# A change to a kernel

A Trainium2 kernel in Tile. Each change is traced through the code before it is run; then its result is given, and at the end why.

## The inputs

From the reference program:

~~~python
D_MODEL = 1024
BATCH = 1
SEQ = 2048
DEPTH = 1
DEC_BATCH = 1
DEC_SEQ = 64
PAST_LEN = 4096
CHUNK = 64
QBLK = 128
SB_HEADS = 8
SB_HEAD_DIM = 128
SB_WIDTH = SB_HEADS * SB_HEAD_DIM
POOL_WINDOWS = (2, 4, 8, 16)
POOL_GROUPS = len(POOL_WINDOWS)
POOL_WIDTH = D_MODEL
POOL_GROUP_DIM = POOL_WIDTH // POOL_GROUPS
POOL_BUF = max(POOL_WINDOWS) - 1
IN_COLS = 4 * SB_WIDTH + 2 * POOL_WIDTH + 2 * D_MODEL
EPS = 1e-6
kernel_name = "stickbreak_pool_gated_hybrid_step"
_drawn_inputs = setup_inputs
def setup_inputs(seed: int = 0) -> dict:
    key = jax.random.key(seed)
    ks = jax.random.split(key, 13)
    f = jnp.float32
    nrm = lambda k, s, sc: jax.random.normal(k, s, f) * sc
    return {
        "x_prompt": nrm(ks[0], (BATCH, SEQ, D_MODEL), 1.0),
        "x_sample": nrm(ks[1], (DEC_BATCH, DEC_SEQ, D_MODEL), 1.0),
        "cache_k": nrm(ks[2], (DEPTH, DEC_BATCH, PAST_LEN, SB_HEADS, SB_HEAD_DIM), 1.0),
        "cache_v": nrm(ks[3], (DEPTH, DEC_BATCH, PAST_LEN, SB_HEADS, SB_HEAD_DIM), 1.0),
        "state_pool": nrm(ks[4], (DEPTH, DEC_BATCH, POOL_BUF, POOL_WIDTH), 1.0),
        "norm_g": 1.0 + nrm(ks[5], (DEPTH, D_MODEL), 0.05),
        "w_in": nrm(ks[6], (DEPTH, D_MODEL, IN_COLS), D_MODEL ** -0.5),
        "w_pool": nrm(ks[7], (DEPTH, POOL_GROUPS, POOL_GROUP_DIM, POOL_GROUP_DIM), POOL_GROUP_DIM ** -0.5),
        "pool_scale": 1.0 + nrm(ks[8], (DEPTH, POOL_WIDTH), 0.1),
        "w_br_a": nrm(ks[9], (DEPTH, SB_WIDTH, D_MODEL), SB_WIDTH ** -0.5),
        "w_br_b": nrm(ks[10], (DEPTH, POOL_WIDTH, D_MODEL), POOL_WIDTH ** -0.5),
        "w_out": nrm(ks[11], (DEPTH, D_MODEL, D_MODEL), D_MODEL ** -0.5),
        "final_g": 1.0 + nrm(ks[12], (D_MODEL,), 0.05),
    }
def setup_inputs(seed=0):
    import zlib
    import numpy as np
    out = dict(_drawn_inputs(seed))
    spreads = {}
    factors = {'cache_k': 5.235}
    for name, (base, spread) in spreads.items():
        noise = np.random.default_rng([zlib.crc32(name.encode()), seed]).standard_normal(out[name].shape)
        drawn = base * np.exp(spread * noise) if base else spread * noise
        out[name] = __import__('jax').numpy.asarray(drawn.astype(out[name].dtype))
    for name, factor in factors.items():
        out[name] = (out[name] * factor).astype(out[name].dtype)
    return out
~~~

## The kernel

This version passes the check below. Parts that the changes do not touch are left out, as marked.

~~~python
from contextlib import ExitStack
import concourse.bass as bass
import concourse.tile as tile
from concourse import bass_utils, mybir
from concourse.masks import make_identity
from concourse._compat import with_exitstack
F32 = mybir.dt.float32
F32R = mybir.dt.float32r
AF = mybir.ActivationFunctionType
ALU = mybir.AluOpType
PSUM = bass.MemoryType.PSUM
DRAM = bass.MemoryType.DRAM
P = 128
D = 1024
# ... lines 15 to 17 left out
SEQ = 2048
DEC = 64
PAST = 4096
RA = SEQ // 2 + DEC
RB = SEQ // 2
R = SEQ + DEC
WINDOWS = (2, 4, 8, 16)
BUF = 15
EPS = 1e-6
# ... lines 27 to 33 left out
NR = 352
WFORMS = ("b11", "b21", "t2", "t1", "t3", "b22", "t4")
# ... lines 36 to 42 left out
):
    nc = tc.nc
    xp, xs = x_prompt[0], x_sample[0]
    yp, ys = y_prompt[0], y_sample[0]
# ... lines 47 to 50 left out
    dram = ctx.enter_context(tc.tile_pool(name="dram", bufs=1, space=DRAM))
# ... lines 52 to 56 left out
    m_d = dram.tile([D, R], F32, name="m_d")
    tw_d = dram.tile([3, 4, D // 2, D // 2], F32, name="tw_d")
# ... lines 59 to 63 left out
    def split(hi, lo, src, eng=None):
        if eng == "v":
            nc.vector.tensor_copy(hi, src)
        else:
            nc.scalar.copy(hi, src)
        (nc.gpsimd if eng == "g" else nc.vector).tensor_tensor(lo, src, hi.bitcast(F32), op=ALU.subtract)
    def rsqrt_of_mean(out, ss, tmp):
        v = tmp[0]
        nc.vector.tensor_scalar(v, ss, 1.0 / D, EPS, op0=ALU.mult, op1=ALU.add)
        nc.scalar.activation(tmp[1], v, AF.Sqrt)
        nc.vector.reciprocal(out, tmp[1])
        nc.vector.tensor_tensor(tmp[1], out, out, op=ALU.mult)
        nc.vector.tensor_tensor(tmp[1], tmp[1], v, op=ALU.mult)
        nc.vector.tensor_scalar(tmp[1], tmp[1], -0.5, 1.5, op0=ALU.mult, op1=ALU.add)
        nc.vector.tensor_tensor(out, out, tmp[1], op=ALU.mult)
# ... lines 79 to 84 left out
    waiting = []
    def mm_ns(n):
        return max(107.0, n * 0.4167)
    def defer(delay, fn):
        waiting.append((clock[0] + delay, fn))
# ... lines 90 to 116 left out
    with ExitStack() as front:
        pool = front.enter_context(tc.tile_pool(name="front", bufs=1, side="left"))
        psum = front.enter_context(tc.tile_pool(name="fpsum", bufs=2, space=PSUM))
        sidex = ExitStack()
        side = sidex.enter_context(tc.tile_pool(name="side", bufs=1, side="right"))
        attx = ExitStack()
        attp = attx.enter_context(tc.tile_pool(name="attp", bufs=1, side="right"))
# ... lines 124 to 139 left out
        def square_sum(c, b, m, xt):
            jk = attp.tile([P, 528], F32, name="jk", tag="be", bufs=8)
            acc = pool.tile([P, 1], F32, name="acc", tag="acc", bufs=4)
            nc.scalar.activation(jk[0:m, 0:512], xt[0:m, 0:512], AF.Square,
                                 accum_out=ss[0:m, c:c + 1] if b == 0 else acc[0:m])
# ... lines 145 to 148 left out
        def load_x(half, i, b, t):
            src, m = row_tile(half, i)
            nc.sync.dma_start(t[0:m, 0:512], src[:, b * 512:(b + 1) * 512])
            return m
        def norm_gain():
            g = []
            for b in range(2):
                g.append(attp.tile([P, 528], F32, name="g_bc", tag="be", bufs=8))
# ... lines 157 to 177 left out
        def prepare_x0(i0, i1):
            for i in range(i0, i1):
                m = DEC if i == 8 else P
                if 4 <= i < 8:
                    both = attp.tile([P, 2, 512], F32, name="xt2", tag="v", bufs=4)
                for b in range(2):
                    if i < 4:
                        xt = attp.tile([P, 512], F32, name="xt", tag=("khi", "klo")[b], bufs=4)
                    elif i < 8:
                        xt = both[:, b]
                    else:
                        xt = stage("xt")
# ... lines 190 to 202 left out
        def stats1():
            for i in range(8):
                for b in range(2):
                    xt = stage("xs")
# ... lines 207 to 210 left out
        def build_h1(i0, i1):
            gain = norm_gain()
            for i in range(i0, i1):
                for b in range(2):
                    xt = attp.tile([P, 528], F32, name="xb", tag="be", bufs=8)
# ... lines 216 to 218 left out
        def load_w(src, kts, width, eng=None):
# ... lines 220 to 223 left out
            for k in range(0, kts, step):
                raw = pool.tile([P, step, width], F32, name="raw", tag="raw", bufs=3)
# ... lines 226 to 228 left out
        def proj(groups, slabs, eng=None):
            ws = [load_w(win[:, col:col + P], KT, P, eng) for col, _ in slabs]
            for g, (c0, n) in enumerate(groups):
                for (whi, wlo), (_, evac) in zip(ws, slabs):
                    ps = psum.tile([P, 512], F32, name="pj")
# ... lines 234 to 258 left out
        def pool_group(half, gi):
            w = WINDOWS[gi]
            groups = groups_of(half)
            parts, gates = {}, {}
            wraw = pool.tile([P, 2, 256], F32, name="wraw", tag="raw", bufs=3)
# ... lines 264 to 267 left out
            def pooled(hi, lo, t0, n, ext, start):
                cur, width = ext, 1
                while width < w:
                    nxt = side.tile([P, 528], F32, name=f"s{2 * width}")
# ... lines 272 to 284 left out
            def evac_u(s):
                c = gi * 2 + s
                def evac(g, c0, n, ps):
# ... lines 288 to 291 left out
                    last = g == len(groups) - 1
# ... lines 293 to 309 left out
                    if s == 1:
                        for t in range(2):
                            row, r0 = (gi * 2 + t) * P, half * RA + c0
                            gates[t, g] = attp.tile([P, 528], F32, name="gbl", tag="be", bufs=8)
# ... lines 314 to 389 left out
        def head_proj(half, hd, fine=False):
# ... lines 391 to 446 left out
            def evac_g(g, c0, n, ps):
# ... lines 448 to 454 left out
                nc.vector.tensor_tensor(t, ps[:, 0:npr], t, op=ALU.mult)
                if npr < n:
                    t = side.tile([P, P], F32, name="gsm", tag="sgs", bufs=2)
                    nc.scalar.activation(t[:, 0:DEC], ps[:, npr:n], AF.Sigmoid)
                    nc.vector.tensor_tensor(t[:, 0:DEC], ps[:, npr:n], t[:, 0:DEC], op=ALU.mult)
                    nc.sync.dma_start(sg_d[hd], t[:, 0:DEC])
            if fine:
                yield from proj(FINE_B if half else FINE_A, [(OFF_K + col, evac_k), (OFF_V + col, evac_v)], "g")
            else:
                yield from proj(groups, [(OFF_K + col, evac_k)])
                yield from proj(groups, [(OFF_V + col, evac_v)])
            yield from proj(groups, [(OFF_Q + col, evac_q)])
            yield from proj(groups, [(OFF_GA + col, evac_g)])
            heads[half, hd] = out
        def strictly_causal(t, fill):
            nc.gpsimd.affine_select(out=t, in_=t, compare_op=ALU.is_gt, fill=fill, base=0,
                                    pattern=[[-1, P]], channel_multiplier=1)
        def weights_of_block(z, off, carry, diag=False, be=None):
            if be is None:
                be = attp.tile([P, 528], F32, name="be", tag="be", bufs=8)
# ... lines 475 to 477 left out
            if carry is None:
# ... lines 479 to 485 left out
            nc.vector.tensor_tensor_scan(rev, rev, rev, 1.0, op0=ALU.mult, op1=ALU.bypass)
            nxt = attp.tile([P, 1], F32, name="carry", tag="carry", bufs=10)
            nc.gpsimd.tensor_copy(nxt, om[:, off:off + 1])
            nc.vector.tensor_tensor(be[:, off:512], be[:, off:512], om[:, off + 1:513], op=ALU.mult)
            return be, nxt
# ... lines 491 to 493 left out
        class Stream:
            def __init__(self, half):
# ... lines 496 to 501 left out
                self.split = {}
# ... lines 503 to 506 left out
            def scores(self, n):
# ... lines 508 to 510 left out
                for cc in range(2 * self.half - 1, -1, -1):
                    if cc in out["k"]:
                        continue
                    for kind, chunk in (("k", kchunk), ("v", vchunk)):
                        raw = attp.tile([P, 512], F32, name=f"{kind}back", tag=f"{kind}raw", bufs=2)
                        nc.sync.dma_start(raw, kvd[kind, hd, cc])
                        out[kind][cc] = chunk()
                        split(*out[kind][cc], raw, "g")
# ... lines 519 to 523 left out
                qs = slice(i * P, (i + 1) * P)
# ... lines 525 to 530 left out
            def transposes(self, n):
# ... lines 532 to 537 left out
                ahi, alo = self.split[n] = split_weights()
                s = slice(i0 * P, 512)
                split(ahi[:, s], alo[:, s], tr[:, s])
                return 109.0 * (4 - i0)
            def products(self, n):
                hd, qb, c, j = self.units[n]
                vhi, vlo = heads[self.half, hd]["v"][c]
                ahi, alo = self.split.pop(n)
                first, last = c == qb and j == 0, c == 0 and j == 3
                if first:
                    self.acc = psum.tile([P, 512], F32, name="att")
                s = slice(j * P if c == qb else 0, 512)
                js = slice(j * P, (j + 1) * P)
                nc.tensor.matmul(self.acc[:, s], vhi[:, js], ahi[:, s], start=first, stop=False)
                nc.tensor.matmul(self.acc[:, s], vlo[:, js], ahi[:, s], start=False, stop=False)
                nc.tensor.matmul(self.acc[:, s], vhi[:, js], alo[:, s], start=False, stop=last)
                if last:
                    o = outgoing("ao")
                    nc.scalar.copy(o, self.acc)
                    nc.gpsimd.tensor_tensor(o, o, heads[self.half, hd]["g"][qb][:, 0:512], op=ALU.mult)
                    r0 = self.half * RA + (qb - 2 * self.half) * 512
                    nc.sync.dma_start(aT_d[hd * P:(hd + 1) * P, r0:r0 + 512], o)
                return 3 * mm_ns(512 - s.start)
            def steps(self, hd):
                end = len(self.units)
                while self.n < end + 5 and (hd is None or (self.n < end and self.units[self.n][0] == hd)):
                    n = self.n
                    self.n += 1
                    if n < end:
                        yield self.scores(n)
                    if 0 <= n - 4 < end:
                        yield self.transposes(n - 4)
                    if 0 <= n - 5 < end:
                        yield self.products(n - 5)
        def sample_stream():
# ... lines 573 to 576 left out
            def keys(n):
                hp, c = units[n]
                hs = slice(2 * hp, 2 * hp + 2)
                ks = [kchunk(), kchunk()]
                if c == NEW:
# ... lines 582 to 588 left out
                    q2 = [attp.tile([P, 2, P], F32R, name=nm, bufs=1) for nm in ("q2", "q2h")]
                    nc.gpsimd.memset(q2[1].bitcast(F32), 0.0)
                    for hh in range(2):
                        cs = slice(hh * DEC, (hh + 1) * DEC)
                        cl = slice(P - DEC - hh * DEC, P - hh * DEC)
                        split(q2[0][:, hh, cs], q2[0][:, hh, cl], t[:, 0, hh, :], "v")
                        nc.vector.tensor_copy(q2[1][:, hh, cs], t[:, 0, hh, :])
                        split(ks[hh][0][:, 0:DEC], ks[hh][1][:, 0:DEC], t[:, 1, hh, :], "v")
                    qs[hp] = q2
                    st[n] = ks
                    yield 1.0
                    return
                raws = []
                for e in range(2):
                    raw = attp.tile([P, 2, 2 * P], F32, name="kraw", bufs=2)
                    r0 = c * 512 + e * 256
                    nc.sync.dma_start(raw, ck[r0:r0 + 256, hs, :].rearrange("(j p) h d -> p j (h d)", p=P))
                    raws.append(raw)
                for hh in range(2):
# ... lines 608 to 611 left out
                    split(ks[hh][0], ks[hh][1], tr)
                    yield 436.0
                st[n] = ks
            def scores(n):
                hp, c = units[n]
                hs = slice(2 * hp, 2 * hp + 2)
# ... lines 618 to 622 left out
                be = attp.tile([P, 528], F32, name="be", tag="be", bufs=8)
                for hh in range(2):
# ... lines 625 to 630 left out
                    own = slice(hh * DEC, (hh + 1) * DEC)
                    nc.scalar.copy(be[own, off:512], z[P - DEC - hh * DEC:P - hh * DEC, off:512])
                    nc.vector.tensor_tensor(be[own, off:512], z[own, off:512], be[own, off:512], op=ALU.add)
                be, carry[0] = weights_of_block(be, off, None if new else carry[0], be=be)
                vs = []
                for e in range(1 if new else 2):
                    raw = attp.tile([P, 2, 2 * P], F32, name="vraw", bufs=2)
                    v = attp.tile([P, 2, 2, 2, P], F32R, name="v2", tag="v", bufs=4)
                    rv = raw.rearrange("p j (h d) -> p j h d", h=2)
                    if new:
                        for hh in range(2):
                            nc.sync.dma_start(raw[0:DEC, 0, hh * P:(hh + 1) * P], sv_d[2 * hp + hh])
                        split(v[0:DEC, 0, :, 0, :], v[0:DEC, 0, :, 1, :], rv[0:DEC, 0])
                    else:
                        r0 = c * 512 + e * 256
                        nc.sync.dma_start(raw, cv[r0:r0 + 256, hs, :].rearrange("(j p) h d -> p j (h d)", p=P))
                        split(v[:, :, :, 0, :], v[:, :, :, 1, :], rv)
                    vs.append(v)
                st[n] = (be, off, vs)
                return 4 * mm_ns(m) + (107 if new else 0)
            def transposes(n):
# ... lines 652 to 659 left out
                split(a[0:m, 0:nt, :, 0, :], a[0:m, 0:nt, :, 1, :],
# ... lines 661 to 663 left out
            def products(n):
                hp, c = units[n]
                a, vs, m, nt = st.pop(n)
                if c == NEW:
                    accs[0] = psum.tile([P, 512], F32, name="att")
                acc = accs[0]
                for j in range(nt):
                    for hh in range(2):
                        nc.tensor.matmul(acc[:, hh * 256:(hh + 1) * 256],
# ... lines 673 to 675 left out
                if c == 0:
                    parts = []
                    for hh in range(2):
                        o = side.tile([P, P], F32, name="as", tag="sgs", bufs=2)
                        nc.scalar.copy(o, acc[:, hh * 256:hh * 256 + P])
                        nc.vector.tensor_tensor(o, acc[:, hh * 256 + P:(hh + 1) * 256], o, op=ALU.add)
                        parts.append(o)
                    def done():
# ... lines 684 to 687 left out
                        nc.vector.tensor_tensor(o2[:, 0:P], tr[:, 0:P], gs[hp].rearrange("p h q -> p (h q)"),
                                                op=ALU.mult)
                        for hh in range(2):
                            k = 2 * hp + hh
                            nc.sync.dma_start(aT_d[k * P:(k + 1) * P, 1024:RA], o2[:, hh * DEC:(hh + 1) * DEC])
                        return 109.0
                    defer(3000, done)
                return nt * 2 * mm_ns(256)
            end = len(units)
            for n in range(-1, end + 2):
                if n + 1 < end:
                    yield from keys(n + 1)
                if 0 <= n < end:
                    yield scores(n)
                if 0 <= n - 1 < end:
                    yield transposes(n - 1)
                if 0 <= n - 2 < end:
                    yield products(n - 2)
        SAMPLE_NS = 32 * 3070.0 + 4 * 1500.0
        def heads_phase(half, first):
            att = Stream(half)
            pns = 4 * slab_ns(half)
            run((first, pns))
# ... lines 711 to 714 left out
                    load_state()
            settle(True)
            return chain(att.steps(H - 1), att.steps(None)), att.head_ns(H - 1) + 6000.0
        fine_ns = 2 * 24 * mm_ns(256)
        first = head_proj(0, 0, True)
        prepare_x0(0, 2)
        run((build_h0(0, 2), 1.0))
        run((take(first, 1.0), 1.0))
        for i0, i1 in ((2, 4), (4, 6), (6, 9)):
            prepare_x0(i0, i1)
        for i0, i1 in ((2, 4), (4, 6), (6, 9)):
            run((take(first, fine_ns - 1000), fine_ns), (build_h0(i0, i1), 4 * 436.0))
        constants()
        tail_att, tail_ns = heads_phase(0, first)
        pns = slab_ns(0)
        run((tail_att, tail_ns), (chain(*[proj(GROUPS_A, [branch_gate(0, c)]) for c in range(2)]), 2 * pns))
        rest = []
        for g in range(4):
            rest += [proj(GROUPS_A, [branch_gate(0, c)]) for c in (2 * g, 2 * g + 1) if c > 1]
            rest.append(proj(GROUPS_A, [merge_gate(0, 3 * g)]))
            rest.append(pool_group(0, g))
            rest += [proj(GROUPS_A, [merge_gate(0, 3 * g + i)]) for i in (1, 2)]
        rest += [proj(GROUPS_A, [merge_gate(0, c)]) for c in range(12, 2 * KT - 2)]
        run((sample_stream(), SAMPLE_NS), (chain(*rest), 28.0 * pns))
        fin = proj(GROUPS_A, [merge_gate(0, c) for c in (2 * KT - 2, 2 * KT - 1)])
        run((take(fin, 48 * mm_ns(512) - 1), 1.0))
        run((fin, 2 * 24 * (mm_ns(256) + mm_ns(320))), (build_h1(0, 4), 8 * 436.0))
        settle(True)
        first = head_proj(1, 0, True)
        run((take(first, 2 * fine_ns - 1), 2 * fine_ns), (build_h1(4, 8), 8 * 436.0))
        tail_att, tail_ns = heads_phase(1, first)
        pns = slab_ns(1)
        run((tail_att, tail_ns), (chain(*[proj(GROUPS_B, [branch_gate(1, c)]) for c in range(4)]), 4 * pns))
        rest = []
        for g in range(4):
            rest += [proj(GROUPS_B, [branch_gate(1, c)]) for c in (2 * g, 2 * g + 1) if c > 3]
            rest.append(pool_group(1, g))
        rest.append(proj(GROUPS_B, [merge_gate(1, 0)]))
        run((chain(*rest), 1.0))
        settle(True)
        attx.close()
        sidex.close()
        wright = ctx.enter_context(tc.tile_pool(name="wright", bufs=1, side="right"))
        rform = ctx.enter_context(tc.tile_pool(name="rform", bufs=1, side="right"))
        wpool = {nm: wright for nm in WFORMS[:4]}
# ... lines 760 to 776 stand in the diff
            else:
                r, c = (int(x) - 1 for x in nm[1:])
                src = weights[i][r * 512:(r + 1) * 512, c * 512:(c + 1) * 512]
            raw = wright.tile([P, 2, 512], F32, name="wraw", bufs=2)
            nc.sync.dma_start(raw, src[k * P:(k + 2) * P].rearrange("(k p) c -> p k c", p=P))
            def halves():
                if k == 0:
                    wf[i, nm] = [wpool[nm].tile([P, 4, 512], F32R, name=f"{nm}{part}") for part in ("hi", "lo")]
                hi, lo = wf[i, nm]
                split(hi[:, k:k + 2], lo[:, k:k + 2], raw)
            return halves
        def forms(i, nms):
            todo = [(nm, k) for nm in nms for k in (0, 2)]
            ahead = [form_half(i, *h) for h in todo[:2]]
            yield 1.0
            for n in range(len(todo)):
                ahead.pop(0)()
                if n + 2 < len(todo):
                    ahead.append(form_half(i, *todo[n + 2]))
                yield 1.0
        def row_form():
            return [rform.tile([P, 4, NR], F32R, name=nm, bufs=2) for nm in ("rhi", "rlo")]
# ... lines 799 to 805 stand in the diff
                for k in (0, 2):
                    raw = wright.tile([P, 2, 512], F32, name="wraw", bufs=2)
                    src = aT_d[p * 512 + k * P:p * 512 + (k + 2) * P, 0:NR].rearrange("(k p) r -> p k r", p=P)
# ... lines 809 to 817 stand in the diff
    def product(ps, stat, mov, first, cols, rows):
        for k in range(4):
            nc.tensor.matmul(ps, stat[0][:, k, cols], mov[0][:, k, rows], start=first and k == 0, stop=False,
                             skip_group_check=True)
            nc.tensor.matmul(ps, stat[0][:, k, cols], mov[1][:, k, rows], start=False, stop=False,
                             skip_group_check=True)
            nc.tensor.matmul(ps, stat[1][:, k, cols], mov[0][:, k, rows], start=False, stop=k == 3,
                             skip_group_check=True)
    E = mybir.EngineType
    bpsum = ctx.enter_context(tc.tile_pool(name="bpsum", bufs=2, space=PSUM))
    ahead = {}
    def kept(ps, name):
        t = kept_tile(name)
        if len(ps.shape) == 2:
            t = t.rearrange("p a b -> p (a b)")[0:ps.shape[0], 0:ps.shape[1]]
        nc.scalar.copy(t, ps)
        return t
    pairs = [(half * RA + i * P, half * 1024 + i * P) for half in range(2) for i in range(0, 8, 2)]
    merged, of, s34 = {}, {}, {}
    def fetch(n):
        r0 = pairs[n][0]
        merged[n] = [pool.tile([P, 4, 256], F32, name=nm) for nm in ("mt", "mb")]
        for h in range(2):
            nc.sync.dma_start(merged[n][h], m_d[h * 512:(h + 1) * 512, r0:r0 + 256].rearrange("(k p) r -> p k r", p=P))
    def residual(src, m):
        xt = pool.tile([P, D], F32, name="xo", bufs=4)
        nc.sync.dma_start(xt[0:m], src)
        return xt
    def residuals(n):
        r = pairs[n][1]
        return [residual(xp[r + i * P:r + (i + 1) * P], P) for i in range(2)]
    def blocks(n):
        top, bot = merged[n]
        return top[:, :, 0:P], bot[:, :, 0:P], top[:, :, P:], bot[:, :, P:]
    def group(n, names, srcs):
        hi, lo = (t.rearrange("p a b -> p (a b)")[:, 0:len(names) * 512].rearrange("p (j k c) -> p j k c", k=4, c=P)
                  for t in row_form())
        for j, (nm, src) in enumerate(zip(names, srcs)):
            split(hi[:, j], lo[:, j], src)
            of[n, nm] = (hi[:, j], lo[:, j])
    def out_a(n):
        r11, r12, r21, r22 = blocks(n)
        group(n, ("a11", "a12"), (r11, r12))
    def sum_tile(name):
        t = gates.tile([P, 2, NR], F32, name=name, tag="mp", bufs=3)
        return t.rearrange("p a b -> p (a b)")[:, 0:512].rearrange("p (k c) -> p k c", k=4)
    def out_b(n):
        r11, r12, r21, r22 = blocks(n)
        s1, s2 = sum_tile("s1"), sum_tile("s2")
        s34[n] = [kept_tile(nm).rearrange("p a b -> p (a b)")[:, 0:512].rearrange("p (k c) -> p k c", k=4)
                  for nm in ("s3", "s4")]
        nc.vector.tensor_tensor(s1, r21, r22, op=ALU.add)
        nc.vector.tensor_tensor(s2, s1, r11, op=ALU.subtract)
        group(n, ("s2", "s1"), (s2, s1))
        nc.vector.tensor_tensor(s34[n][0], r11, r21, op=ALU.subtract)
        nc.vector.tensor_tensor(s34[n][1], r12, s2, op=ALU.subtract)
    def out_c(n):
        group(n, ("s3", "s4"), s34.pop(n))
    def out_d(n):
        t = wright.tile([P, 2, 512], F32R, name="a22", tag="wraw", bufs=2)
        of[n, "a22"] = [t[:, j].rearrange("p (k c) -> p k c", k=4) for j in range(2)]
        split(*of[n, "a22"], blocks(n)[3])
    with tc.manual_schedule(engines={E.PE, E.DVE, E.Activation, E.SP}):
        gates = ctx.enter_context(tc.tile_pool(name="gates", bufs=1, side="left"))
        rowx = ExitStack()
        rowp = rowx.enter_context(tc.tile_pool(name="rowp", bufs=1, side="left"))
        order = [(i, t, p) for i in range(2) for t in range(3) for p in range(7)]
        leave = [(i, t, a, 4 * b + 2 * cc) for i in range(2) for t in range(3)
                 for a, b in ((0, 0), (1, 1), (0, 1), (1, 0)) for cc in range(2)]
        raws, sgs_, mps, x1, x2, x5, xs_, ys_ = {}, {}, {}, {}, {}, {}, {}, {}
        def load_rows(s, nm):
            i, t, _ = order[s]
            src = (aT_d, bT_d)[i]
            a, b = int(nm[1]) - 1, int(nm[2]) - 1
            raws[nm] = rowp.tile([P, 4, NR], F32, name=nm)
            r0 = (2 * t + a) * NR
            nc.sync.dma_start(raws[nm], src[b * 512:(b + 1) * 512, r0:r0 + NR].rearrange("(k p) r -> p k r", p=P))
        def sum3():
            raws["s3"] = rowp.tile([P, 4, NR], F32, name="s3")
            nc.vector.tensor_tensor(raws["s3"], raws["r11"], raws["r21"], op=ALU.subtract)
        def sum12():
            nc.vector.tensor_tensor(raws["r21"], raws["r21"], raws["r22"], op=ALU.add)
            nc.vector.tensor_tensor(raws["r11"], raws["r21"], raws["r11"], op=ALU.subtract)
        def sum4():
            nc.vector.tensor_tensor(raws["r12"], raws["r12"], raws["r11"], op=ALU.subtract)
        def make(s):
            if s < len(order):
                rf[s] = row_form()
                split(rf[s][0], rf[s][1], raws[("r11", "r12", "r11", "r21", "s3", "r12", "r22")[order[s][2]]])
            elif s == len(order):
                out_a(0)
            else:
                out_b(0)
        def where(n):
            i, t, a, c = leave[n]
            return i, c, slice((2 * t + a) * NR, (2 * t + a + 1) * NR)
        def load_gate(n):
            if n < len(leave):
                i, c, rs = where(n)
                sgs_[n] = gates.tile([P, 2, NR], F32, name="sg", bufs=5)
                r0 = i * D + c * P
                nc.sync.dma_start(sgs_[n], sm_d[r0:r0 + 2 * P, rs].rearrange("(j p) r -> p j r", p=P))
        def load_other(n):
            if n < len(leave) and leave[n][0]:
                i, c, rs = where(n)
                mps[n] = gates.tile([P, 2, NR], F32, name="mp", bufs=3)
                nc.sync.dma_start(mps[n], mp_d[c * P:(c + 2) * P, rs].rearrange("(j p) r -> p j r", p=P))
        count = [0]
        def emit(src, other):
            n = count[0]
            count[0] += 1
            i, c, rs = where(n)
            sg = sgs_.pop(n)
            if other is not None:
                nc.vector.tensor_tensor(other, src, other, op=ALU.add)
                src = other
            nc.vector.tensor_tensor(sg, src, sg, op=ALU.mult)
            if i:
                nc.vector.tensor_tensor(sg, sg, mps.pop(n), op=ALU.add)
            nc.gpsimd.dma_start((mp_d, m_d)[i][c * P:(c + 2) * P, rs].rearrange("(j p) r -> p j r", p=P), sg)
# ... lines 938 to 954 stand in the diff
        for n in range(3):
            load_gate(n)
        load_rows(0, "r12")
        sum3()
        sum12()
        for s, (i, t, p) in enumerate(order):
            r = rf.pop(s)
            more = s - p + 7 < len(order)
            for cc in range(2):
                if p == 0:
                    xs_[cc] = bpsum.tile([P, 2, 512], F32, name="x")
                elif p in (1, 3):
                    ys_[cc] = bpsum.tile([P, 2, 512], F32, name="y")
                acc = (xs_ if p in (0, 2, 4, 6) else ys_)[cc]
                for j in range(2):
                    c = 2 * cc + j
                    product(acc[:, j, 0:NR], wf[i, WFORMS[p]], r, p in (0, 1, 3),
                            slice(c * P, (c + 1) * P), slice(0, NR))
                out = acc[:, :, 0:NR]
                if p == 0:
                    x1[cc] = kept(out, "x1")
                elif p == 1:
                    emit(out, x1[cc])
                elif p == 2:
                    x2[cc] = kept(out, "x2")
                elif p == 3:
                    x5[cc] = kept(out, "x5")
                elif p == 4:
                    emit(out, x5[cc])
                elif p == 5:
                    emit(out, x2[cc])
                else:
                    emit(out, None)
                if cc == 1:
                    make(s + 2)
                    if p == 0:
                        sum4()
                    if more and p == 5:
# ... lines 993 to 1092 stand in the diff
         ((1, 1, SEQ, H, DH), 'float32'), ((1, 1, SEQ, H, DH), 'float32'), ((1, 1, BUF, D), 'float32'),
         ((1, 1, DEC, H, DH), 'float32'), ((1, 1, DEC, H, DH), 'float32'), ((1, 1, BUF, D), 'float32')]
def kernel(**inputs):
    import numpy as _np
    import concourse.bacc as _bacc
    import concourse.tile as _tile
    from concourse import mybir as _mybir
    from concourse.bass_utils import run_bass_kernel_spmd as _run
    nc = _bacc.Bacc("TRN2", target_bir_lowering=False, num_devices=1)
    arrays, args = {}, []
    for name in _INS:
        a = _np.ascontiguousarray(inputs[name])
        arrays[f"in_{name}_dram"] = a
        args.append(nc.dram_tensor(f"in_{name}_dram", a.shape, _mybir.dt.from_np(a.dtype), kind="ExternalInput").ap())
    for i, (shape, dtype) in enumerate(_OUTS):
        dt = _mybir.dt.from_np(_np.dtype(dtype))
        args.append(nc.dram_tensor(f"out_{i}_dram", shape, dt, kind="ExternalOutput").ap())
    with _tile.TileContext(nc) as tc:
        with tc.manual_schedule(engines={_mybir.EngineType.PE}):
            kernel_body(tc, *args)
    r = _run(nc, [arrays], core_ids=[0])
    return tuple(r.results[0][f"out_{i}_dram"] for i in range(len(_OUTS)))
~~~

## The check

Each version is built for the chip and then run in the instruction-level simulator with its race detector on. The run must end, and the outputs must be finite and agree with the reference within bounds. A version can fail by a data race, a semaphore race, a deadlock, NaN or inf, wrong values, a read of memory that it has not written, or a refusal by the build. The simulator fills memory that was never written with NaN and refuses most reads of bytes that still belong to an earlier tile. Tile gives a tile its slot at its first write; tiles of one tag take their slots in the order in which the code first writes them, while other ready work may be reordered; a deadlock over slots is found when the kernel is built. The race detector takes semaphore waits and drains, with what follows from them, as order. Queue order serves between TensorE's matmuls and transposes, except in the row-tile case below; on another engine it does not order a compute instruction's write after an earlier compute instruction's read, whatever the distance. It also counts as data races, when nothing orders them, two engines on one PSUM bank and 32-partition quadrant, reads included; two matmuls from different row tiles of one tiling mode into one bank and quadrant; and two Pool instructions in which different Q7 cores both read or both write the same 16 partitions, the cores being counted from each operand's start partition. A wait on an engine's compute instruction covers its earlier compute instructions. Most reads of SBUF or PSUM bytes last written under another tensor's name are refused, padding included.

## Change 1, to the kernel above

~~~diff
--- before.py
+++ after.py
@@ -760,17 +760,32 @@
         weights = (w_br_a[0], w_br_b[0], w_out[0])
         def kept_tile(name):
             return rform.tile([P, 2, NR], F32, name=name, tag="kept", bufs=4)
+        def differences(t):
+            return ((0, t["b11"], t["b12"], t["b11"]), (2, t["b12"], t["b22"], t["b12"]),
+                    (1, t["b22"], t["b22"], t["b11"]), (3, t["b21"], t["b21"], t["b22"]))
         def weight_sums(i):
             for k in range(4):
                 t = {}
                 for nm, r, c in (("b11", 0, 0), ("b12", 0, 1), ("b22", 1, 1), ("b21", 1, 0)):
                     t[nm] = kept_tile("ws").rearrange("p a b -> p (a b)")[:, 0:512]
                     nc.gpsimd.dma_start(t[nm], weights[i][r * 512 + k * P:r * 512 + (k + 1) * P, c * 512:(c + 1) * 512])
-                for j, out, x, y in ((0, "b11", "b12", "b11"), (2, "b12", "b22", "b12"),
-                                     (1, "b22", "b22", "b11"), (3, "b21", "b21", "b22")):
-                    nc.vector.tensor_tensor(t[out], t[x], t[y], op=ALU.subtract)
-                    nc.gpsimd.dma_start(tw_d[i, j, k * P:(k + 1) * P, :], t[out])
+                for j, out, x, y in differences(t):
+                    nc.gpsimd.tensor_tensor(out, x, y, op=ALU.subtract)
+                    nc.gpsimd.dma_start(tw_d[i, j, k * P:(k + 1) * P, :], out)
                 yield 1.0
+        def sums_step(i, k):
+            t = {}
+            for h in range(2):
+                r = h * 512 + k * P
+                raw = wright.tile([P, 2, 512], F32, name="wraw", bufs=2)
+                nc.sync.dma_start(raw, weights[i][r:r + P, :].rearrange("p (j c) -> p j c", j=2))
+                for j in range(2):
+                    t[f"b{h + 1}{j + 1}"] = raw[:, j]
+            def compute():
+                for j, out, x, y in differences(t):
+                    nc.vector.tensor_tensor(out, x, y, op=ALU.subtract)
+                    nc.gpsimd.dma_start(tw_d[i, j, k * P:(k + 1) * P, :], out)
+            return compute
         def form_half(i, nm, k):
             if nm[0] == "t":
                 src = tw_d[i, int(nm[1]) - 1]
@@ -799,7 +814,6 @@
         wf, rf = {}, {}
         def before_closing():
             yield from weight_sums(0)
-            yield from forms(0, WFORMS[:4])
             yield from weight_sums(1)
             for p in range(2):
                 hi, lo = rf[p] = row_form()
@@ -809,9 +823,9 @@
                     nc.sync.dma_start(raw[:, :, 0:NR], src)
                     split(hi[:, k:k + 2], lo[:, k:k + 2], raw[:, :, 0:NR])
                     yield 1.0
-            yield from weight_sums(2)
+            yield from forms(0, ("b11", "b21", "t1", "t2"))
         run((chain(*[proj(GROUPS_B, [merge_gate(1, c)]) for c in range(1, 2 * KT)]), 15 * slab_ns(1)),
-            (before_closing(), 25.0))
+            (before_closing(), 21.0))
         settle(True)
     wleft = ctx.enter_context(tc.tile_pool(name="wleft", bufs=1, side="left"))
     wpool.update((nm, wleft) for nm in WFORMS[4:])
@@ -938,17 +952,23 @@
             load_other(n + 2)
             load_gate(n + 3)
         when = {}
-        for base, nms, at in ((2, WFORMS[4:], [5, 6, 7, 8, 9, 10]),
-                              (28, WFORMS, [30 + (8 * h) // 5 for h in range(14)]),
-                              (70, WFORMS, list(range(71, 85)))):
-            when.setdefault(base, []).append((base // 28, nms))
+        for i, base, nms, at in ((0, 2, WFORMS[4:], [5, 6, 7, 8, 9, 10]),
+                                 (1, 28, WFORMS, [30 + (8 * h) // 5 for h in range(14)]),
+                                 (2, 70, WFORMS, [71 + h for h in range(10)] + [83, 84, 85, 87])):
+            when.setdefault(base, []).append((i, nms))
             for h in at:
                 when.setdefault(h, []).append(None)
+        sums_at = {11 + 4 * k: k for k in range(4)}
         def weights_at(h):
+            if h - 2 in sums_at:
+                pending.pop()()
             for w in when.get(h, ()):
                 if w is not None:
                     wnext[0] = forms(*w)
                 next(wnext[0])
+            if h in sums_at:
+                pending.append(sums_step(2, sums_at[h]))
+        pending = []
         wnext = [None]
         for nm in ("r21", "r11", "r22"):
             load_rows(0, nm)
@@ -993,100 +1013,134 @@
                         sum3()
                     if more and p == 6:
                         sum12()
-                weights_at(2 * s + cc)
-                if more and (p, cc) in ((2, 0), (3, 0), (5, 0), (5, 1)):
-                    load_rows(s + 7 - p, {2: "r11", 3: "r21", 5: ("r12", "r22")[cc]}[p])
                 if not more and (p, cc) == (4, 1):
                     rowx.close()
                     pool = ctx.enter_context(tc.tile_pool(name="back", bufs=1, side="left"))
                     fetch(0)
+                weights_at(2 * s + cc)
+                if more and (p, cc) in ((2, 0), (3, 0), (5, 0), (5, 1)):
+                    load_rows(s + 7 - p, {2: "r11", 3: "r21", 5: ("r12", "r22")[cc]}[p])
+                if not more and (p, cc) == (6, 0):
                     xts = residuals(0)
+        left, right, whole, cols = slice(0, 512), slice(512, 1024), slice(0, 512), slice(0, P)
+        g_bc = []
+        done = []
+        def norm_sums(i):
+            xt, m, _ = done[i]
+            for b in range(2):
+                jk = pool.tile([P, 512], F32, name="bjk")
+                nc.scalar.activation(jk[0:m], xt[0:m, b * 512:(b + 1) * 512], AF.Square,
+                                     accum_out=acc[b][0:m, i:i + 1])
+        def norm_root(n=2, m=P):
+            nc.vector.tensor_tensor(acc[0][0:m, 0:n], acc[0][0:m, 0:n], acc[1][0:m, 0:n], op=ALU.add)
+            nc.vector.tensor_scalar(acc[2][0:m, 0:n], acc[0][0:m, 0:n], 1.0 / D, EPS, op0=ALU.mult, op1=ALU.add)
+            nc.scalar.activation(acc[3][0:m, 0:n], acc[2][0:m, 0:n], AF.Sqrt)
+        def norm_scale(n=2, m=P):
+            v, tmp, out = (acc[j][0:m, 0:n] for j in (2, 3, 4))
+            nc.vector.reciprocal(out, tmp)
+            nc.vector.tensor_tensor(tmp, out, out, op=ALU.mult)
+            nc.vector.tensor_tensor(tmp, tmp, v, op=ALU.mult)
+            nc.vector.tensor_scalar(tmp, tmp, -0.5, 1.5, op0=ALU.mult, op1=ALU.add)
+            nc.vector.tensor_tensor(out, out, tmp, op=ALU.mult)
+            for i in range(n):
+                xt, m, dst = done[i]
+                for b in range(2):
+                    bs = slice(b * 512, (b + 1) * 512)
+                    nc.vector.scalar_tensor_tensor(xt[0:m, bs], xt[0:m, bs], acc[4][0:m, i:i + 1], g_bc[b][0:m],
+                                                   op0=ALU.mult, op1=ALU.mult)
+                    nc.gpsimd.dma_start(dst[:, bs], xt[0:m, bs])
+        def join(xt, bs, ps, other):
+            if other is not None:
+                nc.vector.tensor_tensor(xt[:, bs], xt[:, bs], other, op=ALU.add)
+            nc.vector.tensor_tensor(xt[:, bs], ps, xt[:, bs], op=ALU.add)
+        def accumulator(nm):
+            return bpsum.tile([P, 2, 512], F32, name=nm)[:, 0]
         weights_at(84)
         out_d(0)
-    wo = {nm: wf[2, nm] for nm in WFORMS}
-    left, right, whole, cols = slice(0, 512), slice(512, 1024), slice(0, 512), slice(0, P)
-    g_bc = []
-    for b in range(2):
-        g_bc.append(gates.tile([P, 2, NR], F32, name="fg_bc", tag="sg", bufs=5).rearrange("p a b -> p (a b)")[:, 0:512])
-        nc.sync.dma_start(g_bc[b], final_g.rearrange("(a d) -> a d", a=1)[:, b * 512:(b + 1) * 512].broadcast_to([P, 512]))
-    def finish(xt, m, dst):
-        acc = [pool.tile([P, 1], F32, name=f"acc{i}", bufs=2) for i in range(4)]
-        for b in range(2):
-            jk = pool.tile([P, 512], F32, name="bjk")
-            nc.scalar.activation(jk[0:m], xt[0:m, b * 512:(b + 1) * 512], AF.Square, accum_out=acc[b][0:m])
-        nc.vector.tensor_tensor(acc[0][0:m], acc[0][0:m], acc[1][0:m], op=ALU.add)
-        rs = pool.tile([P, 1], F32, name="rs", bufs=2)
-        rsqrt_of_mean(rs[0:m], acc[0][0:m], [acc[2][0:m], acc[3][0:m]])
-        for b in range(2):
+        for n, (_, r) in enumerate(pairs):
+            wo = {nm: wf.get((2, nm)) for nm in WFORMS}
+            f = {nm: of.pop((n, nm)) for nm in ("a11", "a12", "s2", "s1", "a22")}
+            last = n + 1 == len(pairs)
+            x = accumulator("x")
+            product(x, f["a11"], wo["b11"], True, cols, whole)
+            x1 = kept(x, "x1")
+            if n:
+                norm_sums(1)
+            else:
+                weights_at(85)
+            z = accumulator("y")
+            product(z, f["a12"], wo["b21"], True, cols, whole)
+            join(xts[0], left, z, x1)
+            if n:
+                norm_root()
+            out_c(n)
+            f.update((nm, of.pop((n, nm))) for nm in ("s3", "s4"))
+            if not last:
+                fetch(n + 1)
+            else:
+                tail = [pool.tile([P, 4, 256], F32, name=nm) for nm in ("mt", "mb")]
+                for h in range(2):
+                    src = m_d[h * 512:(h + 1) * 512, 1024:RA].rearrange("(k p) r -> p k r", p=P)
+                    nc.sync.dma_start(tail[h][:, :, 0:DEC], src)
+            product(x, f["s2"], wo["t2"], False, cols, whole)
+            x2 = kept(x, "x2")
+            if n:
+                norm_scale()
+            y = accumulator("y")
+            product(y, f["s1"], wo["t1"], True, cols, whole)
+            x5 = kept(y, "x5")
+            if n == 0:
+                weights_at(87)
+                wo["t4"] = wf[2, "t4"]
+                acc = [pool.tile([P, 2], F32, name=f"acc{i}") for i in range(5)]
+                for b in range(2):
+                    t = gates.tile([P, 2, NR], F32, name="fg_bc", tag="sg", bufs=5)
+                    g_bc.append(t.rearrange("p a b -> p (a b)")[:, 0:512])
+                    nc.sync.dma_start(g_bc[b], final_g.rearrange("(a d) -> a d", a=1)[:, b * 512:(b + 1) * 512].broadcast_to([P, 512]))
+            if not last:
+                out_a(n + 1)
+            else:
+                both = row_form()
+                for h in range(2):
+                    both[h] = both[h].rearrange("p a b -> p (a b)")[:, 0:512].rearrange("p (k c) -> p k c", k=4)
+                    split(both[h][:, :, 0:DEC], both[h][:, :, DEC:P], tail[h][:, :, 0:DEC])
+            product(x, f["s3"], wo["t3"], False, cols, whole)
+            join(xts[1], right, x, x5)
+            nxt = residuals(n + 1) if not last else [residual(xs, DEC)]
+            product(y, f["s4"], wo["b22"], False, cols, whole)
+            join(xts[0], right, y, x2)
+            done = [(xts[i], P, yp[r + i * P:r + (i + 1) * P]) for i in range(2)]
+            if not last:
+                out_b(n + 1)
+            product(x, f["a22"], wo["t4"], False, cols, whole)
+            norm_sums(0)
+            join(xts[1], left, x, None)
+            if not last:
+                out_d(n + 1)
+            xts = nxt
+        xt = xts[0]
+        norm_sums(1)
+        norm_root()
+        for b, terms in enumerate((((0, "b11"), (1, "b21")), ((0, "b11"), (0, "t1"), (1, "b22")))):
+            ps = accumulator("x")
+            left_to_do = 4 * len(terms)
+            for h, nm in terms:
+                for k in range(4):
+                    first = left_to_do == 4 * len(terms)
+                    left_to_do -= 1
+                    nc.tensor.matmul(ps, both[h][:, k], wo[nm][0][:, k], start=first, stop=False, skip_group_check=True)
+                    nc.tensor.matmul(ps[0:DEC], both[h][:, k, 0:DEC], wo[nm][1][:, k], start=False,
+                                     stop=left_to_do == 0, skip_group_check=True)
             bs = slice(b * 512, (b + 1) * 512)
-            nc.vector.scalar_tensor_tensor(xt[0:m, bs], xt[0:m, bs], rs[0:m], g_bc[b][0:m],
-                                           op0=ALU.mult, op1=ALU.mult)
-            nc.sync.dma_start(dst[:, bs], xt[0:m, bs])
-    def join(xt, bs, ps, other):
-        if other is not None:
-            nc.vector.tensor_tensor(xt[:, bs], xt[:, bs], other, op=ALU.add)
-        nc.vector.tensor_tensor(xt[:, bs], ps, xt[:, bs], op=ALU.add)
-    def accumulator(nm):
-        return bpsum.tile([P, 2, 512], F32, name=nm)[:, 0]
-    for n, (_, r) in enumerate(pairs):
-        f = {nm: of.pop((n, nm)) for nm in ("a11", "a12", "s2", "s1", "a22")}
-        last = n + 1 == len(pairs)
-        x = accumulator("x")
-        product(x, f["a11"], wo["b11"], True, cols, whole)
-        x1 = kept(x, "x1")
-        z = accumulator("y")
-        product(z, f["a12"], wo["b21"], True, cols, whole)
-        out_c(n)
-        f.update((nm, of.pop((n, nm))) for nm in ("s3", "s4"))
-        join(xts[0], left, z, x1)
-        if not last:
-            fetch(n + 1)
-        product(x, f["s2"], wo["t2"], False, cols, whole)
-        x2 = kept(x, "x2")
-        y = accumulator("y")
-        product(y, f["s1"], wo["t1"], True, cols, whole)
-        x5 = kept(y, "x5")
-        if not last:
-            out_a(n + 1)
-            nxt = residuals(n + 1)
-        else:
-            both = row_form()
-            tail = [pool.tile([P, 4, 256], F32, name=nm) for nm in ("mt", "mb")]
-            for h in range(2):
-                src = m_d[h * 512:(h + 1) * 512, 1024:RA].rearrange("(k p) r -> p k r", p=P)
-                nc.sync.dma_start(tail[h][:, :, 0:DEC], src)
-                both[h] = both[h].rearrange("p a b -> p (a b)")[:, 0:512].rearrange("p (k c) -> p k c", k=4)
-                split(both[h][:, :, 0:DEC], both[h][:, :, DEC:P], tail[h][:, :, 0:DEC])
-            xt = residual(xs, DEC)
-        product(x, f["s3"], wo["t3"], False, cols, whole)
-        join(xts[1], right, x, x5)
-        product(y, f["s4"], wo["b22"], False, cols, whole)
-        join(xts[0], right, y, x2)
-        if not last:
-            out_b(n + 1)
-        product(x, f["a22"], wo["t4"], False, cols, whole)
-        join(xts[1], left, x, None)
-        if not last:
-            out_d(n + 1)
-        for i in range(2):
-            finish(xts[i], P, yp[r + i * P:r + (i + 1) * P])
-        if not last:
-            xts = nxt
-    for b, terms in enumerate((((0, "b11"), (1, "b21")), ((0, "b11"), (0, "t1"), (1, "b22")))):
-        ps = accumulator("x")
-        left_to_do = 4 * len(terms)
-        for h, nm in terms:
-            for k in range(4):
-                first = left_to_do == 4 * len(terms)
-                left_to_do -= 1
-                nc.tensor.matmul(ps, both[h][:, k], wo[nm][0][:, k], start=first, stop=False, skip_group_check=True)
-                nc.tensor.matmul(ps[0:DEC], both[h][:, k, 0:DEC], wo[nm][1][:, k], start=False,
-                                 stop=left_to_do == 0, skip_group_check=True)
-        bs = slice(b * 512, (b + 1) * 512)
-        t = kept(ps[DEC:P], "low")
-        nc.vector.tensor_tensor(xt[0:DEC, bs], t, xt[0:DEC, bs], op=ALU.add)
-        nc.vector.tensor_tensor(xt[0:DEC, bs], ps[0:DEC], xt[0:DEC, bs], op=ALU.add)
-    finish(xt, DEC, ys)
+            if b == 0:
+                norm_scale()
+                done = [(xt, DEC, ys)]
+            t = kept(ps[DEC:P], "low")
+            nc.vector.tensor_tensor(xt[0:DEC, bs], t, xt[0:DEC, bs], op=ALU.add)
+            nc.vector.tensor_tensor(xt[0:DEC, bs], ps[0:DEC], xt[0:DEC, bs], op=ALU.add)
+        norm_sums(0)
+        norm_root(1, DEC)
+        norm_scale(1, DEC)
 _INS = ['x_prompt', 'x_sample', 'cache_k', 'cache_v', 'state_pool', 'norm_g', 'w_in', 'w_pool',
         'pool_scale', 'w_br_a', 'w_br_b', 'w_out', 'final_g']
 _OUTS = [((1, SEQ, D), 'float32'), ((1, DEC, D), 'float32'),
~~~

### Trace

1. The hunks, in the diff's order.
 - `differences(t)` returns tiles in place of names. `weight_sums` subtracts on `nc.gpsimd`, in place, on `kept` slots.
 - New `sums_step(i, k)` takes two `wraw` tiles ([P,2,512], bufs=2), and a later `compute` subtracts on DVE and stores to `tw_d[2]`.
 - `before_closing` reorders: `weight_sums(2)` goes, and `forms(0, ("b11","b21","t1","t2"))` moves to the end.
 - `when` gets a new timetable for i=2, `[71..80] + [83, 84, 85, 87]`. `sums_at` is {11:0, 15:1, 19:2, 23:3}.
 - `residuals(0)` moves to (p, cc) == (6, 0), and `weights_at` follows `fetch(0)`.
 - The last stage is now indented into the `manual_schedule` block. The norm is split into `norm_sums`, `norm_root` and `norm_scale`, with `acc` as five [P,2] tiles, and `weights_at(85)` and `weights_at(87)` fall inside trip n=0.

2. Does `differences` keep the arithmetic? With the old names, j=0 gives b11 = b12-b11, j=2 gives b12 = b22-b12, j=1 gives b22 = b22-(new b11), and j=3 gives b21 = b21-(new b22). The tuples name the same tiles in that order. A Pool subtract reads and writes SBUF fp32 only; the Trainium skill bars Pool from PSUM, not from this. All operands start at partition 0, so each core keeps its own 16 partitions. The in-place write of `b12` follows a read by the earlier subtract on the same tile, an access pair that Tile tracks. This closes.

3. Does `forms(0, ...)` in another order matter? Tiles are named `f"{nm}{part}"`, one slot each, and are looked up by name. `tw_d[0]` is stored by `weight_sums(0)` long before. Closed.

4. Do `sums_step` tiles collide with `forms(0, WFORMS[4:])`? That generator has 6 halves; base h=2 loads halves 0 and 1, and h=5..10 run n=0..5. At h=10 both `wraw` slots have had their last reader issued. At h=11 `sums_step(2,0)` loads two tiles, and h=13 computes from them. A middle trip loads at 19 and computes at 21; the last loads at 23 and computes at 25. The next generator loads at h=28. The Pool stores depend only on earlier DVE work. Closed; `tw_d[2]` is complete well before h=70 reads it.

5. Are the i=2 forms written over weights still in use? Each weight has one slot, and order indices 35..41 use the i=1 weights. `b11` is last used at h=71 and written at 71 and 72, after the product. `t3` is last used at h=79, written at 79 and 80. `b22` is last used at 81, written at 83 and 84. `t4` is last used at 83, written at 85 and 87. All are after their readers in PE order. Closed.

6. Which `wraw` slots are held when `out_d(0)` runs? The generator for i=2 has 14 halves. Its first `next` at h=70 allocates and loads halves 0 and 1. Each later `next` runs `ahead.pop(0)()` for half n and then, if `n + 2 < len(todo)`, calls `form_half` for half n+2, which takes a `wraw` tile and issues its `nc.sync.dma_start`.
 - h=71: n=0 read, half 2 loaded.
 - h=80: n=9 read, half 11 loaded.
 - h=83: n=10 read, half 12 loaded (`t4`, k=0).
 - h=84: n=11 read, half 13 loaded (`t4`, k=2).
 - h=85: n=12 read. h=87: n=13 read.
 The main loop's greatest h is 2*41+1 = 83, so 84 is the explicit call. After it, halves 12 and 13 own both slots, and neither has been read.

7. What comes next in the code? `weights_at(84)` is followed at once by `out_d(0)`: `t = wright.tile([P, 2, 512], F32R, name="a22", tag="wraw", bufs=2)`, then `split(*of[n, "a22"], blocks(n)[3])`. The split is `nc.scalar.copy(hi, src)` and a DVE subtract; the copy is the first write of `a22`. It is the third live tile of a tag with two slots, so it needs half 12's slot.

8. Could half 12 be released before that copy? Its only readers are in `halves()`: `split(hi[:, k:k + 2], lo[:, k:k + 2], raw)`, an ACT copy and a DVE subtract, run by `weights_at(85)`. That call stands in trip n=0, after `product(x, f["a11"], ...)` and `kept(x, "x1")`, hence after `out_d(0)`. Both places are inside `tc.manual_schedule(engines={E.PE, E.DVE, E.Activation, E.SP})`, which fixes the written order on ACT and DVE. So the ACT copy into `a22` waits for the ACT copy out of half 12, which sits behind it on the same engine. Half 13 is read later still, at 87. In the earlier timetable `range(71,85)` ran n=13 at h=84, so nothing was pending when `out_d(0)` came. The new timetable leaves two.

9. Does another reading break the cycle? The tag of `name="wraw"` has to be `wraw`, as `sg` and `fg_bc` with `tag="sg"` show the same convention. A tag's tiles are first written in code order, so `a22` cannot go ahead of halves 12 and 13; their SP loads need only the slots freed at 83 and 84 and so take both. The cycle holds.

10. The remaining places. `kept` (bufs=4) in a trip: s3, s4, x1, x2, then x5 into x1's slot, freed by `join(xts[0], left, z, x1)`; closed. `rhi`/`rlo` (bufs=2): `out_c` needs the a11/a12 group, released after the z product; `out_a(n + 1)` needs s2/s1, released after the y product. Closed. `acc` is created at n=0 before `norm_sums(0)`; `wo["t4"]` is set after half 12 made it. `xo` (bufs=4): the stores of trip n are issued in trip n+1's `norm_scale`, before `residuals(n + 2)`. `mt`/`mb` are refetched after `out_d(n)` has read them. `x` and `y` hold 2 banks times 2 bufs each, 8 in all, as before.

11. The forecast: the slot cycle between `a22` and the two `t4` halves on tag `wraw` is certain on every schedule that keeps ACT in written order, and is met when the kernel is built. No other fault was found that comes earlier. A deadlock is expected.

Verdict before the run: it deadlocks (chance of passing: 6 in 100).

### Result

The version deadlocked.

~~~text
DeadlockException: Deadlock detected!
Tile a22_27213 (needed by I-27214, InstTensorCopy from kernel.py::68) is waiting for a slot of tag 'wraw' of pool 'wright' (bufs=2); all of that tag's slots are held by wraw_27207, wraw_27211.
Tile mb_27257 (needed by I-27259, InstDMACopy from kernel.py::855) is waiting for a slot of tag 'mb' (without tag= or offset=, a tile's tag is its name) of pool 'back' (bufs=1); all of that tag's slots are held by mb_27050.
If the tiles on a line above must be live at the same time, raise bufs= for their tag or give some of them another tag.
  line 1164, in kernel: with _tile.TileContext(nc) as tc:
~~~

## Trying a fix

Steps 6 to 8 found this fault: `wraw_27207` and `wraw_27211` match halves 12 and 13 of `t4`, and `a22_27213` is requested by `out_d(0)`. The `mb` line follows: `mb_27050` is fetched by `fetch(0)`, still unread by `out_d(0)`, and `fetch(1)` waits for it.

~~~diff
--- before.py
+++ after.py
@@ -1057,8 +1057,7 @@
             return bpsum.tile([P, 2, 512], F32, name=nm)[:, 0]
         weights_at(84)
-        out_d(0)
         for n, (_, r) in enumerate(pairs):
             wo = {nm: wf.get((2, nm)) for nm in WFORMS}
-            f = {nm: of.pop((n, nm)) for nm in ("a11", "a12", "s2", "s1", "a22")}
+            f = {nm: of.pop((n, nm)) for nm in ("a11", "a12", "s2", "s1")}
             last = n + 1 == len(pairs)
             x = accumulator("x")
@@ -1069,4 +1068,5 @@
             else:
                 weights_at(85)
+                out_d(0)
             z = accumulator("y")
             product(z, f["a12"], wo["b21"], True, cols, whole)
@@ -1075,5 +1075,5 @@
                 norm_root()
             out_c(n)
-            f.update((nm, of.pop((n, nm))) for nm in ("s3", "s4"))
+            f.update((nm, of.pop((n, nm))) for nm in ("s3", "s4", "a22"))
             if not last:
                 fetch(n + 1)
~~~

After `weights_at(85)` both readers of half 12 stand before `out_d(0)`, so `a22` takes that slot while half 13 keeps the other until 87. The read of `mb` still precedes `fetch(1)`, and `f` gets `a22` before its product. The timetable stays and no tile is added. The remaining risk is a fault elsewhere in the large change, in the norm, the sums or left-out lines, that the build's deadlock hid. Chance of passing: 85 in 100.

The patched version passed the check.

The pass confirms that the order after `weights_at(85)` can be scheduled, and that the moved read of `mb` and the later pop of `a22` give right values; the patched version was not run on a chip. The patch cures the fault and keeps 85 and 87. It gives up the `a22` split ahead of the last stage: that split now precedes `join(xts[0], left, z, x1)`. No other place needs mending.

## Why change 1 failed

The deciding rule is that a tile's first write waits until the tile in one slot of its tag has been read for the last time, and that wait can never end if in every slot the last reads include one that must come after the waiting write, as one written later on the same engine must when that engine is held to written order. The code's engine list, with `E.Activation` and `E.DVE`, and the message's "all of that tag's slots are held" supply it.

The kernel before the change had the same `weights_at(84)` and `out_d(0)`, but `list(range(71, 85))` protected them: all fourteen halves had been split by 84.

On a chip. The build stops while the instructions are being ordered, so no program exists and nothing reaches a chip.

The trace in hindsight. The forecast of a deadlock was right. Step 4's "before h=70 reads it" is a slip that leaves its conclusion standing, since h=70 loads only the `b11` halves from `weights`, and `tw_d[2]` is first read at h=73, when n=2 loads the first `t2` half. Steps 6 to 8 decided it, and the result bears out step 9's conclusion that the cycle holds.

Step 10's "`mt`/`mb` are refetched after `out_d(n)` has read them" holds in written order, and still does in the patched version; it did not carry the stall on to `fetch(1)`, which is the message's `mb` line. The trace named no second fault, and the patched version passed with the code of the other places unchanged.

To carry over. When a change moves the last steps of a load-ahead generator past another user of the same tag, count which halves are loaded but unread at that user's first write, and, if they fill every slot, check whether each has a reader that must come after that write, as one written later on the write's own engine must when that engine is held to written order.
